# A change to a kernel

A Trainium2 kernel in Tile. Each change is traced through the code before it is run; then its result is given, and at the end why.

## The inputs

From the reference program:

~~~python
D_MODEL = 2048
BATCH = 1
SEQ = 512
DEPTH = 1
CHUNK = 64
LEFT_CHUNKS = 8
BAND = LEFT_CHUNKS + 1
D_MIX = D_MODEL
D_ATTN = D_MIX // 2
D_CONV = D_MIX - D_ATTN
HEAD_DIM = 64
N_HEADS = D_ATTN // HEAD_DIM
REL_CLIP = 256
N_REL = 2 * REL_CLIP + 1
CONV_WIDTH = 3
D_IN_PROJ = 3 * D_ATTN + 3 * D_CONV
N_GROUPS = 4
EXPERTS_PER_GROUP = 8
N_EXPERTS = N_GROUPS * EXPERTS_PER_GROUP
TOP_K_INNER = 2
D_EXPERT = 512
MOE_BLOCK = 128
EPS = 1e-6
NEG_INF = -1e30
kernel_name = "hymba_chunk_attn_shortconv_hiermoe"
_drawn_inputs = setup_inputs
def setup_inputs(seed: int = 0) -> dict:
    key = jax.random.key(seed)
    ks = jax.random.split(key, 18)
    f32 = jnp.float32
    nrm = lambda k, shape, sc: (jax.random.normal(k, shape, f32) * sc).astype(f32)
    return {
        "x": nrm(ks[0], (BATCH, SEQ, D_MODEL), 1.0),
        "norm1": 1.0 + nrm(ks[1], (DEPTH, D_MODEL), 0.02),
        "w_in": nrm(ks[2], (DEPTH, D_MODEL, D_IN_PROJ), D_MODEL ** -0.5),
        "rel_bias": nrm(ks[3], (DEPTH, N_HEADS, N_REL), 0.1),
        "conv_w": nrm(ks[4], (DEPTH, CONV_WIDTH, D_CONV), CONV_WIDTH ** -0.5),
        "g_out_attn": 1.0 + nrm(ks[5], (DEPTH, D_ATTN), 0.02),
        "g_out_conv": 1.0 + nrm(ks[6], (DEPTH, D_CONV), 0.02),
        "w_out": nrm(ks[7], (DEPTH, D_MIX, D_MODEL), D_MIX ** -0.5),
        "norm2": 1.0 + nrm(ks[8], (DEPTH, D_MODEL), 0.02),
        "w_router_group": nrm(ks[9], (DEPTH, D_MODEL, N_GROUPS), D_MODEL ** -0.5),
        "b_router_group": nrm(ks[10], (DEPTH, N_GROUPS), 0.01),
        "w_router_expert": nrm(ks[11], (DEPTH, D_MODEL, N_EXPERTS), D_MODEL ** -0.5),
        "b_router_expert": nrm(ks[12], (DEPTH, N_EXPERTS), 0.01),
        "w_gate": nrm(ks[13], (DEPTH, N_EXPERTS, D_MODEL, D_EXPERT), D_MODEL ** -0.5),
        "w_up": nrm(ks[14], (DEPTH, N_EXPERTS, D_MODEL, D_EXPERT), D_MODEL ** -0.5),
        "w_down": nrm(ks[15], (DEPTH, N_EXPERTS, D_EXPERT, D_MODEL), D_EXPERT ** -0.5),
        "norm_final": 1.0 + nrm(ks[16], (D_MODEL,), 0.02),
    }
def setup_inputs(seed=0):
    import zlib
    import numpy as np
    out = dict(_drawn_inputs(seed))
    spreads = {}
    factors = {'g_out_attn': 2.93,
     'g_out_conv': 3.88,
     'norm2': 2.875,
     'b_router_group': 6.654,
     'b_router_expert': 7.548,
     'norm_final': 2.907}
    for name, (base, spread) in spreads.items():
        noise = np.random.default_rng([zlib.crc32(name.encode()), seed]).standard_normal(out[name].shape)
        drawn = base * np.exp(spread * noise) if base else spread * noise
        out[name] = __import__('jax').numpy.asarray(drawn.astype(out[name].dtype))
    for name, factor in factors.items():
        out[name] = (out[name] * factor).astype(out[name].dtype)
    return out
~~~

## The kernel

This version passes the check below. Parts that the changes do not touch are left out, as marked.

~~~python
from contextlib import ExitStack
import numpy as np
import concourse.bass as bass
import concourse.tile as tile
from concourse import mybir
from concourse._compat import with_exitstack
from concourse.masks import make_identity
F32 = mybir.dt.float32
F32R = mybir.dt.float32r
BF = mybir.dt.bfloat16
I32 = mybir.dt.int32
AF = mybir.ActivationFunctionType
ALU = mybir.AluOpType
AX = mybir.AxisListType
PSUM = bass.MemoryType.PSUM
P = 128
S = 512
D = 2048
KT = D // P
NT = S // P
H = 16
DH = 64
NE = 32
NG = 4
EG = 8
SLOT = 64
NOV = 16
# ... lines 28 to 42 left out
def tile_hymba_moe_layer(ctx, tc, xr, xT, smalls, wr, nf, b3, wv, wt, wo, wgu, wd, out, dbg=None):
    nc = tc.nc
    dbg = dbg or {}
    def pool(stack, name, bufs=1, space=None, side="left"):
        kw = dict(name=name, bufs=bufs, reuse_waits="tile", side=side)
        if space is not None:
            kw["space"] = space
        return stack.enter_context(tc.tile_pool(**kw))
    cs = pool(ctx, "cs")
    sm = cs.tile([P, NSM], F32, name="sm")
    def smc(k):
        a, b = _OFF[k]
        return sm[:, a:b]
    ident = cs.tile([P, P], F32, name="ident")
    tri = cs.tile([P, P], BF, name="tri")
    onesb = cs.tile([P, P], BF, name="onesb")
# ... lines 59 to 62 left out
    sac = cs.tile([P, 2 * NT], F32, name="sac")
    ssq2 = cs.tile([P, NT, 4], F32, name="ssq2")
    rs2 = cs.tile([P, NT], F32, name="rs2")
    def rsqrt(dst, src, scale, w):
        nc.vector.tensor_scalar(dst, src, scale, EPS, ALU.mult, ALU.add)
        nc.gpsimd.tensor_tensor(dst, dst, mhalf[:, 0:w], ALU.pow)
# ... lines 69 to 75 left out
    dense = ExitStack()
# ... lines 77 to 129 left out
    def rstd1():
# ... lines 131 to 136 left out
        rp = psT.tile([P, S], F32, name="pst", tag="pst")
# ... lines 138 to 140 left out
    PASS = ((0, 0), (0, 1), (1, 0))
    fill = []
    def run_fill(n):
        for _ in range(min(n, len(fill))):
# ... lines 145 to 147 left out
    def proj_v(b):
        ps = [pp.tile([P, S], F32, name="pp", tag="pp") for _ in range(NT)]
        for c in range(4):
# ... lines 151 to 153 left out
            for hf in range(2):
                w = split_w(raw[:, 2 * hf:2 * hf + 2, :], [P, 2, S])
                for j in range(2):
                    kt = 4 * c + 2 * hf + j
# ... lines 158 to 165 left out
    def proj_t(hb, nfill=None):
        ps = [pp.tile([P, S], F32, name="pp", tag="pp") for _ in range(2)]
        raws = [load_w(wt[hb, c], [P, 8, 256]) for c in range(2)]
        ws = [split_w(raws[0][:, 0:4, :], [P, 4, 256])]
        for s4 in range(4):
# ... lines 171 to 174 left out
            for j in range(4):
                kt = 4 * s4 + j
# ... lines 177 to 225 left out
    def attention(g, L1, R1, R2):
        seq = []
        for c in range(2):
            ct = 2 * g + c
# ... lines 230 to 248 left out
    for g in range(4):
        L1, R1, R2 = [], [], []
        ps = proj_t(g, FR)
        for c in range(2):
            tmp = ap.tile([P, S], F32, name="tmp", tag="tmp", bufs=2)
# ... lines 254 to 261 left out
        ps = proj_t(4 + g, FR)
        drain_fill()
        for c in range(2):
            tmp = ap.tile([P, S], F32, name="tmp", tag="tmp", bufs=2)
            nc.vector.tensor_tensor(tmp, ps[c], rstdB, ALU.mult)
            for par in range(2):
                lo, hi = 64 * par, 64 * par + 64
                r1 = ap.tile([P, S], F32R, name="R1", tag="R1", bufs=4)
                r2 = ap.tile([P, S], F32R, name="R2", tag="R2", bufs=4)
                nc.scalar.copy(r1[0:64], tmp[lo:hi])
                nc.scalar.copy(r1[64:128], tmp[lo:hi])
                nc.vector.tensor_tensor(r2[0:64], tmp[lo:hi], r1[lo:hi].bitcast(F32), ALU.subtract)
                nc.vector.tensor_tensor(r2[64:128], tmp[lo:hi], r1[lo:hi].bitcast(F32), ALU.subtract)
                R1.append(r1)
                R2.append(r2)
        attention(g, L1, R1, R2)
    cw = smc("cw").rearrange("p (c w) -> p c w", c=8)
    for hb in range(4):
        us, ys = [], []
        ps = proj_t(8 + hb, FR)
        for c in range(2):
            u = ap.tile([P, S], F32, name="u", tag="u", bufs=2)
            nc.vector.tensor_tensor(u, ps[c], rstdB, ALU.mult)
            us.append(u)
        ps = proj_t(12 + hb, FR)
        for c in range(2):
            ct = 2 * hb + c
            z = ap.tile([P, S + 2], F32, name="z", tag="tmp", bufs=2)
# ... lines 290 to 292 left out
            nc.vector.tensor_tensor(cg, ps[c], rstdB, ALU.mult)
            nc.gpsimd.tensor_tensor(z[:, 2:S + 2], cg, us[c], ALU.mult)
            nc.scalar.activation(y, z[:, 2:S + 2], AF.Copy, scale=cw[:, ct, 2:3])
            nc.vector.scalar_tensor_tensor(y, z[:, 1:S + 1], cw[:, ct, 1:2], y, ALU.mult, ALU.add)
            nc.vector.scalar_tensor_tensor(y, z[:, 0:S], cw[:, ct, 0:1], y, ALU.mult, ALU.add)
            ys.append(y)
        ps = proj_t(16 + hb)
        for c in range(2):
            ct = 2 * hb + c
            bg = ap.tile([P, S], F32, name="bg", tag="pt", bufs=4)
            sq = ap.tile([P, S], F32, name="sqc", tag="pt", bufs=4)
            nc.vector.tensor_tensor(bg, ps[c], rstdB, ALU.mult)
            nc.gpsimd.tensor_tensor(CT[:, ct, :], bg, ys[c], ALU.mult)
            nc.scalar.activation(sq, CT[:, ct, :], AF.Square)
            nc.gpsimd.tensor_tensor(accC, accC, sq, ALU.add)
    attn.close()
    psA.close()
    phA.close()
    if "at" in dbg:
        nc.sync.dma_start(dbg["at"], AT)
        nc.sync.dma_start(dbg["ct"], CT)
    xp = pool(ctx, "xp")
    X = xp.tile([P, NT, D], F32, name="X")
    bt = pool(ctx, "bt")
    def load_b():
        for t in range(NT):
# ... lines 319 to 325 stand in the diff
    map_ = pool(mixAs, "map", side="right")
    mC, mA = [None] * 4, [None] * 4
    for pl, mm, nm in ((mcp, mC, "mC"), (map_, mA, "mA")):
        for c in (3, 2, 1, 0):
            mm[c] = (pl.tile([P, 2, S], F32R, name=f"{nm}h{c}"), pl.tile([P, 2, S], F32R, name=f"{nm}l{c}"))
    gout = smc("gout")
    psB = ExitStack()
    psR = pool(psB, "psR", bufs=1, space=PSUM, side="right")
    psL = pool(psB, "psL", bufs=1, space=PSUM, side="right")
    psPs = ExitStack()
    psP = pool(psPs, "psP", bufs=6, space=PSUM)
    def mix_split(src, mm, o, ct):
        g = gout[:, o + ct:o + ct + 1]
        hi, lo = (m[:, ct % 2, :] for m in mm[ct // 2])
        nc.scalar.activation(hi, src[:, ct, :], AF.Copy, scale=g)
        nc.vector.scalar_tensor_tensor(lo, src[:, ct, :], g, hi.bitcast(F32), ALU.mult, ALU.subtract)
    for ct in range(8):
        mix_split(AT, mA, 0, ct)
    def norms():
        sps = psR.tile([P, 2 * NT], F32, name="tr", tag="tr")
        for k, acc in enumerate((accA, accC)):
            for t in range(NT):
                nc.tensor.matmul(sps[:, 4 * k + t:4 * k + t + 1], acc[:, P * t:P * t + P], onesf,
                                 start=True, stop=True)
        nc.vector.tensor_copy(sac, sps)
        rsqrt(sac, sac, 1.0 / 1024, 8)
# ... lines 352 to 377 stand in the diff
    chunks = {}
    def load_e(src):
        n = nload[0]
        nload[0] += 1
        k = n if n < ONCE0 else n - ONCE0 + 100 if n < ONCE0 + 4 else (n - 4) % RING
        if k < 6:
            t = P3[:, 2048 * k:2048 * k + 2048]
        elif k >= 100:
            t = once[:, k - 100, :]
        else:
            t = er1.tile([P, 2048], F32, name="ew", tag="ew", bufs=RING - 6)
        nc.sync.dma_start(t, src)
        return t
    def prefetch(e, lo=0, hi=12):
        srcs = [wgu[e, c] for c in range(8)] + [wd[e, c] for c in range(4)]
        chunks.setdefault(e, []).extend(load_e(s) for s in srcs[lo:hi])
    def sumsq(db, t):
        junk = bt.tile([P, S], F32, name="junk", tag="junk", bufs=1)
        nc.scalar.activation(junk, X[:, t, S * db:S * db + S], AF.Square, accum_out=ssq2[:, t, db:db + 1])
    for db in range(3):
        out_half(db, 0, mA)
        out_half(db, 1, mC)
        for t in range(NT):
            sumsq(db, t)
        for q in range(4):
            kt = 4 * db + q
            tr = psR.tile([P, S], F32, name="tr", tag="tr")
            for t in range(NT):
                nc.tensor.transpose(tr[:, P * t:P * t + P], X[:, t, P * kt:P * kt + P], ident)
            xt = bt.tile([P, S], F32, name="x1T", tag="x1T", bufs=2)
            nc.scalar.copy(xt, tr)
            nc.tensor.matmul(lgp, wrr[:, kt, :], xt, start=kt == 0, stop=kt == 11)
        if db < 2:
            prefetch(0, 3 * db, 3 * db + 3)
    out_half(3, 0, mA)
    mixAs.close()
    accp = pool(ctx, "accp")
# ... lines 415 to 421 stand in the diff
    prefetch(0, 10, 12)
    prefetch(1, 0, 3)
# ... lines 424 to 519 stand in the diff
        def unit(kt):
            if kt % 4 == 0:
                box.append(psX.tile([P, 4, w], F32, name="xps", tag="gx", bufs=3))
            ps = box[-1]
            for t in range(NT):
                nc.tensor.matmul(ps[:, kt % 4, :], X[:, t, P * kt:P * kt + P], Sm[:, t, :],
                                 start=t == 0, stop=t == NT - 1)
            if kt % 4 == 3:
                nc.vector.tensor_tensor(xg[:, kt - 3:kt + 1, :], ps,
                                        g2b[:, kt - 3:kt + 1].unsqueeze(2).to_broadcast([P, 4, w]), ALU.mult)
        return xg, [lambda kt=kt: unit(kt) for kt in range(KT)]
    todo = []
    def run(n):
        for _ in range(min(n, len(todo))):
            todo.pop(0)()
    def gate_up(xg, offs, ch, nf_, pre=None):
        pss = [psX.tile([P, S], F32, name="gu", tag="gx", bufs=3) for _ in offs]
        for c in range(8):
            w = ch[c].rearrange("p (j g f) -> p j g f", j=2, g=2)
            if pre is not None:
                pre(c)
            for j in range(2):
                kt = 2 * c + j
                for o, ps in zip(offs, pss):
                    for g in range(2):
                        nc.tensor.matmul(ps[64 * g:64 * g + 64, :], xg[:, kt, o:o + SLOT], w[:, j, g, :],
                                         start=kt == 0, stop=kt == KT - 1)
            run(nf_ if isinstance(nf_, int) else nf_[c])
        return pss
    def act1(ps, rcol):
        sg = bt.tile([SLOT, S], F32, name="sg", tag="junk", bufs=1)
        a = bt.tile([SLOT, S], F32, name="a", tag="r1", bufs=1)
        nc.scalar.activation(sg, ps[0:64, :], AF.Silu, scale=rcol[0:64])
        nc.vector.scalar_tensor_tensor(a, ps[64:128, :], rcol[64:128], sg, ALU.mult, ALU.mult)
        return a
    def act2(a):
        tp = psM.tile([P, 4, SLOT], F32, name="mp", tag="cb", bufs=3)
        for f in range(4):
            nc.tensor.transpose(tp[:, f, :], a[:, P * f:P * f + P], ident[0:64, 0:64])
        aT = wk.tile([P, 4, SLOT], F32, name="aT", tag="aT", bufs=2)
        nc.scalar.copy(aT, tp)
        return aT
    def down(halves, ch, Yh, Yl, nf_, post=None):
        for db in range(4):
            w = ch[8 + db].rearrange("p (f c) -> p f c", f=4)
            for aT, wcol, r0 in halves:
                ps = psX.tile([P, 256], F32, name="dn", tag="dn", bufs=2)
# ... lines 567 to 570 left out
                for hh in range(2):
                    c0 = 512 * db + 256 * hh
                    src = ps[64 * hh:64 * hh + 64, :]
                    wc = wcol[64 * hh:64 * hh + 64]
                    nc.scalar.activation(Yh[r0:r0 + 64, c0:c0 + 256], src, AF.Copy, scale=wc)
                    nc.vector.scalar_tensor_tensor(Yl[r0:r0 + 64, c0:c0 + 256], src, wc,
                                                   Yh[r0:r0 + 64, c0:c0 + 256].bitcast(F32), ALU.mult, ALU.subtract)
            if post is not None:
                post(db)
            run(nf_)
    def gate_up_light(xg, o, ch, nf_, pre=None):
        ps = psX.tile([P, S], F32, name="gu", tag="gx", bufs=3)
        for c in range(8):
            w = ch[c].rearrange("p (j g f) -> p j g f", j=2, g=2)
            if pre is not None:
                pre(c)
            for j in range(2):
                for g in range(2):
                    r = 64 * j + 32 * g
                    nc.tensor.matmul(ps[r:r + 32, :], xg[:, 2 * c + j, o:o + 32], w[:, j, g, :],
                                     start=c == 0, stop=c == 7)
            run(nf_)
# ... lines 593 to 606 stand in the diff
            nc.tensor.transpose(tp[:, f, :], a[:, P * f:P * f + P], ident[0:32, 0:32])
        aT = wk.tile([P, 4, 32], F32, name="aTl", tag="aT", bufs=2)
        nc.scalar.copy(aT, tp)
        run(1)
        return aT
    def down_light(aT, ch, w32, Yh, Yl, r0, nf_, post=None):
        for dp in range(2):
            ps = psX.tile([P, 256], F32, name="dn", tag="dn", bufs=2)
            ws = [ch[8 + 2 * dp + b].rearrange("p (f c) -> p f c", f=4) for b in range(2)]
            for f in range(4):
                for k in range(4):
                    nc.tensor.matmul(ps[32 * k:32 * k + 32, :], aT[:, f, :],
                                     ws[k // 2][:, f, 256 * (k % 2):256 * (k % 2) + 256],
                                     start=f == 0, stop=f == 3)
            for k in range(4):
                c0 = 1024 * dp + 256 * k
                src, wc = ps[32 * k:32 * k + 32, :], w32[32 * k:32 * k + 32]
                nc.scalar.activation(Yh[r0:r0 + 32, c0:c0 + 256], src, AF.Copy, scale=wc)
                nc.vector.scalar_tensor_tensor(Yl[r0:r0 + 32, c0:c0 + 256], src, wc,
                                               Yh[r0:r0 + 32, c0:c0 + 256].bitcast(F32), ALU.mult, ALU.subtract)
            if post is not None:
# ... lines 628 to 630 left out
    def slot_t(Sm, w):
        tp = psM.tile([w, S], F32, name="mp", tag="cb", bufs=3)
        for t in range(NT):
            nc.tensor.transpose(tp[:, P * t:P * t + P], Sm[:, t, :], ident)
        ST = bt.tile([w, S], F32R, name="ST", tag="x1T", bufs=2)
        nc.vector.tensor_copy(ST, tp)
        return ST
    def comb(ST, Yh, Yl, w, t, db, base):
        sl = slice(S * db, S * db + S)
        cb = psM.tile([P, S], F32, name="cb", tag="cb", bufs=3)
        nc.tensor.matmul(cb, ST[:, P * t:P * t + P], Yh[0:w, sl], start=True, stop=False)
        nc.tensor.matmul(cb, ST[:, P * t:P * t + P], Yl[0:w, sl], start=False, stop=True)
        nc.vector.tensor_tensor(ACC[:, t, sl], base[:, t, sl], cb, ALU.add)
    def comb_units(Sm, Yh, Yl, w, base):
        box = []
        us = [lambda: box.append(slot_t(Sm, w))]
        for db in range(4):
# ... lines 648 to 660 stand in the diff
        r = rt([P, NT, 2, NE], f"rhs{k}")
        nc.vector.tensor_tensor(r[:, :, 0, :], OHk[k], wgt.unsqueeze(2).to_broadcast([P, NT, NE]), ALU.mult)
# ... lines 663 to 691 stand in the diff
    yp = pool(ctx, "yp")
    NV = NE + len(HEAVY)
    eidx, cap = smc("eidx"), smc("cap")
    key = rt([P, NE], "key", keep=True)
    rank = rt([P, NE], "rank", keep=True)
    perm = rt([P, NE], "perm", keep=True)
    npos = rt([P, NE], "npos", keep=True)
    xe = rt([P, NE], "xe", keep=True)
    xtot = rt([P, 1], "xtot", keep=True)
    ctl = rt([1, NE + 1], "ctl", I32, keep=True)
    ovi = rt([1, NOV], "ovi", I32, keep=True)
    RKv = rt([P, NT, NV], "RKv", keep=True)
    WRv = rt([P, 2, NV], "WRv", keep=True)
    W32 = rt([P, NE - LIGHT], "W32", keep=True)
    Wh = rt([P, NT, len(HEAVY), 2], "Wh", keep=True)
    ovt = None
    def sq3(ap2, a):
        return ap2.rearrange("p (a b) -> p a b", a=a)
    def pick(dst, m, row, sc, a):
        nc.vector.tensor_tensor(sc, m, row.unsqueeze(1).to_broadcast([P, a, NE]), ALU.mult)
        nc.vector.tensor_reduce(dst, sc, AX.X, ALU.add)
    def perm_matrix(m):
        nc.vector.tensor_tensor(m, rank.unsqueeze(1).to_broadcast([P, NE, NE]),
                                eidx.unsqueeze(2).to_broadcast([P, NE, NE]), ALU.is_equal)
    def order():
        ta = wk.tile([P, 2048], F32, name="ta", tag="xg", bufs=2)
        m, sc = sq3(ta[:, 0:1024], NE), sq3(ta[:, 1024:2048], NE)
        nc.vector.scalar_tensor_tensor(key, cnt, 32.0, smc("rev"), ALU.mult, ALU.add)
        nc.vector.tensor_tensor(sc, key.unsqueeze(1).to_broadcast([P, NE, NE]),
                                key.unsqueeze(2).to_broadcast([P, NE, NE]), ALU.is_gt)
        nc.vector.tensor_reduce(rank, sc, AX.X, ALU.add)
# ... lines 723 to 725 left out
        for t in range(NT):
            pick(RKv[:, t, 0:NE], m, RK[:, t, :], sc, NE)
        for k in range(2):
            pick(WRv[:, k, 0:NE], m, WR[:, k, :], sc, NE)
        for j, h in enumerate(HEAVY):
            nc.vector.tensor_scalar(RKv[:, :, NE + j:NE + j + 1], RKv[:, :, h:h + 1], -float(SLOT), None, ALU.add)
            sch = sq3(ta[:, 1024:1024 + NT * NE], NT)
            nc.vector.tensor_tensor(sch, wtok, m[:, h:h + 1, :].to_broadcast([P, NT, NE]), ALU.mult)
            nc.vector.tensor_reduce(Wh[:, :, j, 0:1], sch, AX.X, ALU.add)
            nc.vector.tensor_copy(Wh[:, :, j, 1:2], rs2.unsqueeze(2))
# ... lines 736 to 738 left out
        pick(npos, m, cnt, sc, NE)
        sc7 = ta[:, 1024:1024 + NE * 8].rearrange("p (a b) -> p a b", a=NE)
        nc.vector.tensor_tensor(npos, npos, cap, ALU.subtract)
        nc.vector.tensor_tensor(sc7, npos.unsqueeze(2).to_broadcast([P, NE, 8]),
                                smc("thr").unsqueeze(1).to_broadcast([P, NE, 8]), ALU.is_gt)
        nc.vector.tensor_reduce(xe, sc7, AX.X, ALU.add)
        nc.vector.tensor_reduce(xtot, xe, AX.X, ALU.add)
        nc.vector.tensor_copy(ctl[:, NE:NE + 1], xtot[0:1, :])
    def slot_values(dst, rkcol, vals):
        rm = bt.tile([P, NT, 2, SLOT], F32, name="rm", tag="r1", bufs=1)
        for d in range(2):
            nc.vector.tensor_tensor(rm[:, :, d, :], iota1.unsqueeze(1).to_broadcast([P, NT, SLOT]),
                                    rkcol.to_broadcast([P, NT, SLOT]), ALU.is_equal)
        lp = psM.tile([P, 2], F32, name="mp", tag="cb", bufs=3)
        for t in range(NT):
            nc.tensor.matmul(lp, rm[:, t, :, :], vals[:, t, :], start=t == 0, stop=t == NT - 1)
        nc.vector.tensor_copy(dst, lp)
    def ytile():
        Yh = yp.tile([P, D], F32R, name="Yh", tag="Yh", bufs=1)
        Yl = yp.tile([P, D], F32R, name="Yl", tag="Yl", bufs=1)
# ... lines 759 to 765 stand in the diff
        cmp = sq3(ta[:, 0:1024], NE)
        EO, df = sq3(ta[:, 1024:1536], NOV), sq3(ta[:, 1536:2048], NOV)
        ge, mo = sq3(tb[:, 0:512], NOV), sq3(tb[:, 512:1024], NOV)
        st, ob, eo, wp = tb[:, 1024:1056], tb[:, 1056:1072], tb[:, 1072:1088], tb[:, 1088:1120]
        sc = sq3(tb[:, 0:1024], NE)
        nc.vector.tensor_tensor(cmp, eidx.unsqueeze(1).to_broadcast([P, NE, NE]),
                                eidx.unsqueeze(2).to_broadcast([P, NE, NE]), ALU.is_lt)
        pick(st, cmp, xe, cmp, NE)
        oi = eidx[:, 0:NOV].unsqueeze(2).to_broadcast([P, NOV, NE])
        nc.vector.tensor_tensor(df, oi, st.unsqueeze(1).to_broadcast([P, NOV, NE]), ALU.subtract)
        nc.vector.tensor_tensor(EO, df, xe.unsqueeze(1).to_broadcast([P, NOV, NE]), ALU.is_lt)
        nc.vector.tensor_scalar(ge, df, 0.0, None, ALU.is_ge)
        nc.vector.tensor_tensor(EO, EO, ge, ALU.mult)
        nc.vector.scalar_tensor_tensor(df, df, float(SLOT), cap.unsqueeze(1).to_broadcast([P, NOV, NE]),
                                       ALU.mult, ALU.add)
        nc.vector.tensor_tensor(df, df, EO, ALU.mult)
        nc.vector.tensor_reduce(ob, df, AX.X, ALU.add)
        pick(eo, EO, perm, df, NOV)
        nc.vector.tensor_copy(ovi, eo[0:1, :])
        for t in range(NT):
            pick(RKo[:, t, :], EO, RKv[:, t, 0:NE], mo, NOV)
            nc.vector.tensor_tensor(RKo[:, t, :], RKo[:, t, :], ob, ALU.subtract)
        perm_matrix(cmp)
        for t in range(NT):
            pick(wp, cmp, wtok[:, t, :], sc, NE)
            pick(Wo[:, t, :], EO, wp, mo, NOV)
    def overflow_block():
        e = nc.sync.value_load(ovi[0:1, 0:1], min_val=0, max_val=NE - 1)
        RKo, Wo, tmp = (sq3(ovt[:, k, :], NT) for k in range(3))
        rhs_o = sq3(ovt[:, 3, 0:2 * NT], NT)
        So = select(RKo[:, :, 0:1], 1)
        xo, us = gather_units(So, SLOT)
# ... lines 798 to 800 left out
        nc.vector.tensor_copy(rhs_o[:, :, 1:2], rs2.unsqueeze(2))
        wro = wk.tile([P, 2], F32, name="wro", tag="wro", bufs=1)
        slot_values(wro, RKo[:, :, 0:1], rhs_o)
        ch = [load_e(wgu[bass.ds(e, 1), c].rearrange("o p f -> (o p) f")) for c in range(8)]
        ps, = gate_up(xo, (0,), ch, 0)
# ... lines 806 to 809 left out
        for u in comb_units(So, Yh, Yl, SLOT, ACC):
            u()
        for arr in (RKo, Wo):
            nc.vector.tensor_copy(tmp[:, :, 0:NOV - 1], arr[:, :, 1:NOV])
            nc.vector.tensor_copy(arr[:, :, 0:NOV - 1], tmp[:, :, 0:NOV - 1])
        tmpi = wk.tile([1, NOV], I32, name="shi", tag="shi", bufs=1)
        nc.vector.tensor_copy(tmpi[:, 0:NOV - 1], ovi[:, 1:NOV])
        nc.vector.tensor_copy(ovi[:, 0:NOV - 1], tmpi[:, 0:NOV - 1])
    def overflow():
        nblk = nc.values_load(ctl[0:1, NE:NE + 1], min_val=0, max_val=NOV - 1,
# ... lines 820 to 835 left out
    def pump(n):
        used[0] += n
        while nload[0] < 12 * len(loads):
# ... lines 839 to 849 left out
            src = wgu[e, c] if c < 8 else wd[e, c - 8]
# ... lines 851 to 860 left out
    def rcol(c):
# ... lines 862 to 864 left out
    def rows(p):
        n = len(units[p])
        Sm = select(vcols(units[p]), n, P // n)
# ... lines 868 to 870 left out
    def step(p):
        nonlocal cur, prev, nfb
        c0, c1 = units[p][:2]
        Sm, xg, gu_ = cur
        cur = None
# ... lines 876 to 879 left out
        if p and not last and not late(p + 1):
            cur = rows(p + 1)
            todo.extend(cur[2])
        Yh, Yl = ytile()
        pre = None
        if p and late(p):
            def pre(c):
                if c % 2 == 0:
                    for u in gu_[2 * c:2 * c + 4]:
                        u()
        if len(units[p]) == 4:
            for i, c in enumerate(units[p]):
                ps = gate_up_light(xg, 32 * i, chunks[c], 1, None if i else pre)
                pump(8)
                aT = act_light(ps, rcol(c))
                down_light(aT, chunks[c], W32[:, c - LIGHT:c - LIGHT + 1], Yh, Yl, 32 * i, 1)
                pump(4)
        elif heavy:
            ps0, ps1 = gate_up(xg, (0, SLOT), chunks[c0], 2)
            pump(8)
            run(1)
            aTs = [act2(act1(ps, rcol(c))) for ps, c in ((ps0, c0), (ps1, c1))]
            down([(aTs[0], wcol(c0), 0), (aTs[1], wcol(c1), SLOT)], chunks[c0], Yh, Yl, 0)
            pump(4)
        else:
            if p == 0:
                ps = ps_first
            else:
                ps, = gate_up(xg, (0,), chunks[c0], (2, 2, 2, 2, 2, 2, 1, 1), pre)
            pump(8)
            if p:
                run(5)
                aT = act2(act1(ps, rcol(c0)))
            else:
                aT = act2(act1(ps, WR[:, 1, 0:1]))
                order()
                cur = rows(1)
                todo.extend(cur[2])
            down([(aT, wcol(c0) if p else WR[:, 0, 0:1], 0)], chunks[c0], Yh, Yl, 1 if p else 0)
            pump(4)
            if last:
                run(len(todo))
                nfb = wk.tile([P, D], F32, name="nfb", tag="xg", bufs=2)
                nc.scalar.dma_start(nfb, nf.to_broadcast([P, D]))
                ST = slot_t(Sm, 2 * SLOT)
            ps, = gate_up(xg, (SLOT,), chunks[c1], (1, 1, 1, 1, 1, 1, 1, 0) if p else 2)
            pump(8)
            run(len(todo))
            aT = act2(act1(ps, rcol(c1)))
            def finish(db):
                for t in range(NT):
                    comb(ST, Yh, Yl, 2 * SLOT, t, db, ACC)
                    sumsq_f(t, db)
            down([(aT, wcol(c1), SLOT)], chunks[c1], Yh, Yl, 0, finish if last else None)
            pump(4)
# ... lines 935 to 949 stand in the diff
    for t in range(NT):
        nc.vector.scalar_tensor_tensor(ACC[:, t, :], ACC[:, t, :], rsf[:, t:t + 1], nfb, ALU.mult, ALU.mult)
        nc.sync.dma_start(out[:, t, :], ACC[:, t, :])
def _layout(inputs):
    f = np.float32
    g = {k: np.asarray(v) for k, v in inputs.items()}
    x = g["x"][0]
    A = {}
    A["xr"] = x.reshape(NT, P, D).transpose(1, 0, 2)
    A["xT"] = x.T.reshape(KT, P, S).transpose(1, 0, 2)
    def col(v):
        return v.reshape(-1, P).T
    rb = np.concatenate([g["b_router_group"][0], g["b_router_expert"][0]])
    cst = {
        "g1": col(g["norm1"][0]),
        "gout": np.concatenate([col(g["g_out_attn"][0]), col(g["g_out_conv"][0])], axis=1),
        "g2": col(g["norm2"][0]),
        "cw": g["conv_w"][0].reshape(3, 8, P).transpose(2, 1, 0).reshape(P, 24),
        "rb": np.broadcast_to(rb, (P, 36)),
        "iota1": np.broadcast_to(np.arange(1, 65, dtype=f), (P, 64)),
        "desc": np.broadcast_to(np.arange(8, 0, -1, dtype=f), (P, 8)),
# ... lines 971 to 976 left out
    A["smalls"] = np.concatenate([cst[k] for k, _ in _COLS], axis=1)
    wr = np.concatenate([g["w_router_group"][0], g["w_router_expert"][0], np.zeros((D, 28), f)], axis=1)
    A["wr"] = wr.reshape(KT, P, 64).transpose(1, 0, 2)
    A["nf"] = g["norm_final"].reshape(1, D)
# ... lines 981 to 992 left out
    A["wd"] = g["w_down"][0].reshape(NE, 4, P, 4, S).transpose(0, 3, 2, 1, 4).reshape(NE, 4, P, D)
    return {k: np.ascontiguousarray(v, dtype=v.dtype) for k, v in A.items()}
_INS = ["xr", "xT", "smalls", "wr", "nf", "b3", "wv", "wt", "wo", "wgu", "wd"]
def kernel(**inputs):
# ... lines 997 to 1002 left out
    for name in _INS:
        a = A[name]
        arrays[f"in_{name}_dram"] = a
        args.append(nc.dram_tensor(f"in_{name}_dram", a.shape, mybir.dt.from_np(a.dtype), kind="ExternalInput").ap())
    args.append(nc.dram_tensor("out_0_dram", (P, NT, D), F32, kind="ExternalOutput").ap())
# ... lines 1008 to 1012 left out
~~~

## The check

Each version is built for the chip and then run in the instruction-level simulator with its race detector on. The run must end, and the outputs must be finite and agree with the reference within bounds. A version can fail by a data race, a semaphore race, a deadlock, NaN or inf, wrong values, a read of memory that it has not written, or a refusal by the build. The simulator fills memory that was never written with NaN and refuses most reads of bytes that still belong to an earlier tile. Tile gives a tile its slot at its first write; tiles of one tag take their slots in the order in which the code first writes them, while other ready work may be reordered; a deadlock over slots is found when the kernel is built.

## Change 1, to the kernel above

~~~diff
--- before.py
+++ after.py
@@ -319,7 +319,7 @@
             nc.sync.dma_start(X[:, t, :], xr[:, t, :])
         nc.sync.dma_start(wrr, wr)
         nc.vector.tensor_tensor(wrr, wrr, smc("g2").unsqueeze(2).to_broadcast([P, KT, 64]), ALU.mult)
-    wrr = bt.tile([P, KT, 64], F32, name="wrr", tag="wrr", bufs=1)
+    wrr = pool(dense, "wrrp", side="right").tile([P, KT, 64], F32, name="wrr", tag="wrr", bufs=1)
     mixCs = ExitStack()
     mcp = pool(mixCs, "mcp", side="right")
     mixAs = ExitStack()
@@ -352,26 +352,37 @@
         for ct in range(8):
             mix_split(CT, mC, 8, ct)
     lgp = psL.tile([64, S], F32, name="lgp", tag="lg")
-    def out_half(db, k, m):
+    def out_half(db, k, m, tail=None):
         ps = [psP.tile([P, S], F32, name="po", tag="po") for _ in range(NT)]
         raws = [load_w(wo[db, 2 * k + c], [P, 4, S]) for c in range(2)]
         ws = [split_w(raws[0][:, 0:2, :], [P, 2, S])]
+        def prods(t, ct):
+            for n, (a, bb) in enumerate(PASS):
+                nc.tensor.matmul(ps[t], m[ct // 2][a][:, ct % 2, P * t:P * t + P], ws[ct // 2][bb][:, ct % 2, :],
+                                 start=ct == 0 and n == 0, stop=ct == 7 and n == 2)
+        def add(t):
+            xs = X[:, t, S * db:S * db + S]
+            nc.vector.scalar_tensor_tensor(xs, ps[t], sac[:, 4 * k + t:4 * k + t + 1], xs, ALU.mult, ALU.add)
         for s2 in range(4):
             if s2 < 3:
                 o = 2 * ((s2 + 1) % 2)
                 ws.append(split_w(raws[(s2 + 1) // 2][:, o:o + 2, :], [P, 2, S]))
-            for j in range(2):
-                ct = 2 * s2 + j
-                for t in range(NT):
-                    for n, (a, bb) in enumerate(PASS):
-                        nc.tensor.matmul(ps[t], m[ct // 2][a][:, ct % 2, P * t:P * t + P], ws[s2][bb][:, j, :],
-                                         start=ct == 0 and n == 0, stop=ct == 7 and n == 2)
+            if tail is None or s2 < 2:
+                for ct in (2 * s2, 2 * s2 + 1):
+                    for t in range(NT):
+                        prods(t, ct)
             if db == 0 and k == 0 and s2 == 0:
                 norms()
                 load_b()
         for t in range(NT):
-            xs = X[:, t, S * db:S * db + S]
-            nc.vector.scalar_tensor_tensor(xs, ps[t], sac[:, 4 * k + t:4 * k + t + 1], xs, ALU.mult, ALU.add)
+            if tail is not None:
+                prods(t, 4)
+                prods(t, 5)
+                tail(t, 0)
+                prods(t, 6)
+                prods(t, 7)
+                tail(t, 1)
+            add(t)
     er1 = None
     once = None
     nload = [0]
@@ -415,7 +426,60 @@
     ACC = accp.tile([P, NT, D], F32, name="ACC")
     once = ACC
     prefetch(0, 6, 10)
-    out_half(3, 1, mC)
+    rp = pool(ctx, "rp")
+    lgT = bt.tile([64, S], F32, name="lgT", tag="r1", bufs=1)
+    nc.scalar.copy(lgT, lgp)
+    lps = psR.tile([P, NT, 64], F32, name="lps", tag="tr")
+    lg = rp.tile([P, NT, 36], F32, name="lg")
+    gsel = rp.tile([P, NT, 4], F32, name="gsel")
+    oo = [rp.tile([P, NT, 8], F32, name=f"o{k}") for k in range(2)]
+    mm = [rp.tile([P, NT], F32, name=f"m{k}") for k in range(3)]
+    OH = rp.tile([P, NT, NE], BF, name="OH")
+    xts = {}
+    def x1_rows(t):
+        sumsq(3, t)
+        nc.vector.tensor_reduce(rs2[:, t:t + 1], ssq2[:, t, :], AX.X, ALU.add)
+        rsqrt(rs2[:, t:t + 1], rs2[:, t:t + 1], 1.0 / D, 1)
+        tr = psP.tile([P, 4, P], F32, name="tr3", tag="po")
+        for q in range(4):
+            nc.tensor.transpose(tr[:, q, :], X[:, t, P * (12 + q):P * (13 + q)], ident)
+        xts[t] = bt.tile([P, 4, P], F32, name="x1T", tag="x1T", bufs=2)
+        nc.vector.tensor_copy(xts[t][:, 0:2, :], tr[:, 0:2, :])
+        nc.scalar.copy(xts[t][:, 2:4, :], tr[:, 2:4, :])
+    def first_max(o, m, src, n):
+        v = rp.tile([P, 1], F32, name="v", tag="v", bufs=4)
+        nc.vector.tensor_reduce(m, src, AX.X, ALU.max)
+        nc.vector.scalar_tensor_tensor(o, src, m, smc("desc")[:, 8 - n:8], ALU.is_equal, ALU.mult)
+        nc.vector.tensor_reduce(v, o, AX.X, ALU.max)
+        nc.vector.tensor_scalar(o, o, v, None, ALU.is_equal)
+    def route(t):
+        nc.tensor.matmul(lps[:, t, :], lgT[:, P * t:P * t + P], ident[0:64, 0:64], start=True, stop=False)
+        for q in range(4):
+            nc.tensor.matmul(lps[:, t, :], xts[t][:, q, :], wrr[:, 12 + q, :], start=False, stop=q == 3)
+        l = lg[:, t, :]
+        nc.vector.scalar_tensor_tensor(l, lps[:, t, 0:36], rs2[:, t:t + 1], smc("rb"), ALU.mult, ALU.add)
+        gs, o1, o2 = gsel[:, t, :], oo[0][:, t, :], oo[1][:, t, :]
+        first_max(gs, mm[0][:, t:t + 1], l[:, 0:4], 4)
+        em = rp.tile([P, 4, 8], F32, name="em", tag="em", bufs=2)
+        es = rp.tile([P, 2, 8], F32, name="es", tag="es", bufs=2)
+        nc.vector.tensor_tensor(em, l[:, 4:36].rearrange("p (g e) -> p g e", g=4),
+                                gs.unsqueeze(2).to_broadcast([P, 4, 8]), ALU.mult)
+        nc.vector.tensor_reduce(es[:, 0, :], em.rearrange("p g e -> p e g"), AX.X, ALU.add)
+        first_max(o1, mm[1][:, t:t + 1], es[:, 0, :], 8)
+        nc.vector.scalar_tensor_tensor(es[:, 1, :], o1, -3e38, es[:, 0, :], ALU.mult, ALU.add)
+        first_max(o2, mm[2][:, t:t + 1], es[:, 1, :], 8)
+        ob = rp.tile([P, 8], F32, name="ob", tag="ob", bufs=2)
+        nc.vector.tensor_tensor(ob, o1, o2, ALU.add)
+        nc.vector.tensor_tensor(OH[:, t, :].rearrange("p (g e) -> p g e", g=4),
+                                gs.unsqueeze(2).to_broadcast([P, 4, 8]),
+                                ob.unsqueeze(1).to_broadcast([P, 4, 8]), ALU.mult)
+    def tail(t, h):
+        if t:
+            (route if h else x1_rows)(t - 1)
+    with tc.manual_schedule(engines={mybir.EngineType.PE}):
+        out_half(3, 1, mC, tail)
+        x1_rows(NT - 1)
+        route(NT - 1)
     mixCs.close()
     dense.close()
     er1 = pool(ctx, "er1", side="right")
@@ -424,96 +488,63 @@
     wk = pool(ctx, "wk")
     rstack = ExitStack()
     rtp = pool(rstack, "rtp")
-    lgT = rtp.tile([64, S], F32, name="lgT")
-    nc.scalar.copy(lgT, lgp)
-    lg3 = psP.tile([64, S], F32, name="lg3", tag="po")
-    for t in range(NT):
-        tr = psP.tile([P, 4, P], F32, name="tr3", tag="po")
-        for q in range(4):
-            nc.tensor.transpose(tr[:, q, :], X[:, t, P * (12 + q):P * (13 + q)], ident)
-        xt = bt.tile([P, 4, P], F32, name="x1T", tag="x1T", bufs=2)
-        sumsq(3, t)
-        if t < 2:
-            sq_last = nc.scalar.copy(xt, tr)
-        else:
-            nc.vector.tensor_copy(xt, tr)
-        for q in range(4):
-            nc.tensor.matmul(lg3[:, P * t:P * t + P], wrr[:, 12 + q, :], xt[:, q, :],
-                             start=q == 0, stop=q == 3)
-        nc.vector.tensor_tensor(lgT[:, P * t:P * t + P], lgT[:, P * t:P * t + P], lg3[:, P * t:P * t + P], ALU.add)
     psPs.close()
+    psX = pool(ctx, "psX", space=PSUM)
+    if "lg" in dbg:
+        nc.sync.dma_start(dbg["lg"], lg)
     def rt(shape, name, dt=F32, keep=False):
         return (wk if keep else rtp).tile(shape, dt, name=name)
-    lps = psR.tile([P, NT, 64], F32, name="tr", tag="tr")
-    for t in range(NT):
-        nc.tensor.transpose(lps[:, t, :], lgT[:, P * t:P * t + P], ident[0:64, 0:64])
-    nc.vector.tensor_reduce(rs2, ssq2, AX.X, ALU.add)
-    rsqrt(rs2, rs2, 1.0 / D, NT)
-    lg = rt([P, NT, 36], "lg")
-    for t in range(NT):
-        nc.vector.scalar_tensor_tensor(lg[:, t, :], lps[:, t, 0:36], rs2[:, t:t + 1], smc("rb"), ALU.mult, ALU.add)
-    if "lg" in dbg:
-        nc.sync.dma_start(dbg["lg"], lg)
-    def first_max(src, n, nm):
-        m = rt([P, NT], nm + "m")
-        o = rt([P, NT, n], nm + "o")
-        d = smc("desc")[:, 8 - n:8].unsqueeze(1).to_broadcast([P, NT, n])
-        v = rt([P, NT], nm + "v")
-        nc.vector.tensor_reduce(m, src, AX.X, ALU.max)
-        nc.vector.tensor_tensor(o, src, m.unsqueeze(2).to_broadcast([P, NT, n]), ALU.is_equal)
-        nc.vector.tensor_tensor(o, o, d, ALU.mult)
-        nc.vector.tensor_reduce(v, o, AX.X, ALU.max)
-        nc.vector.tensor_tensor(o, o, v.unsqueeze(2).to_broadcast([P, NT, n]), ALU.is_equal)
-        return o, m
-    gl = lg[:, :, 0:4]
-    gsel, gm = first_max(gl, 4, "g")
-    gd = rt([P, NT, 4], "gd")
-    gs = rt([P, NT], "gs")
-    nc.vector.tensor_tensor(gd, gl, gm.unsqueeze(2).to_broadcast([P, NT, 4]), ALU.subtract)
-    nc.scalar.activation(gd, gd, AF.Exp)
-    nc.vector.tensor_reduce(gs, gd, AX.X, ALU.add)
-    em = rt([P, NT, 4, 8], "em")
-    es = rt([P, NT, 8], "es")
-    nc.vector.tensor_tensor(em, lg[:, :, 4:36].rearrange("p t (g e) -> p t g e", g=4),
-                            gsel.unsqueeze(3).to_broadcast([P, NT, 4, 8]), ALU.mult)
-    nc.vector.tensor_reduce(es, em.rearrange("p t g e -> p t e g"), AX.X, ALU.add)
-    o1, m1 = first_max(es, 8, "a")
-    es2 = rt([P, NT, 8], "es2")
-    nc.vector.scalar_tensor_tensor(es2, o1, -3e38, es, ALU.mult, ALU.add)
-    o2, m2 = first_max(es2, 8, "b")
-    w1 = rt([P, NT], "w1")
-    w2 = rt([P, NT], "w2")
-    nc.vector.tensor_tensor(w2, m2, m1, ALU.subtract)
-    nc.scalar.activation(w2, w2, AF.Exp)
-    nc.vector.scalar_tensor_tensor(w1, w2, 1.0, gs, ALU.add, ALU.mult)
-    nc.vector.reciprocal(w1, w1)
-    nc.vector.tensor_tensor(w2, w2, w1, ALU.mult)
-    OHk = []
-    for k, o in enumerate((o1, o2)):
-        oh = rt([P, NT, 4, 8], f"oh{k}")
-        nc.vector.tensor_tensor(oh, gsel.unsqueeze(3).to_broadcast([P, NT, 4, 8]),
-                                o.unsqueeze(2).to_broadcast([P, NT, 4, 8]), ALU.mult)
-        OHk.append(oh.rearrange("p t g e -> p t (g e)"))
-    OH = rt([P, NT, NE], "OH", BF)
-    nc.vector.tensor_tensor(OH, OHk[0], OHk[1], ALU.add)
-    rkp = psL.tile([P, NT, NE], F32, name="rkp", tag="lg")
-    nc.tensor.matmul(rkp, tri, OH, start=True, stop=False)
-    for t in range(NT - 1):
-        nc.tensor.matmul(rkp[:, t + 1:NT, :], onesb, OH[:, t:t + 1, :].to_broadcast([P, NT - 1 - t, NE]),
-                         start=False, stop=t == NT - 2)
-    rk = rt([P, NT, NE], "rk")
-    RK = rt([P, NT, NE], "RK", keep=True)
-    nc.vector.tensor_copy(rk, rkp)
-    nc.vector.scalar_tensor_tensor(RK, rk, 1.0, OH, ALU.add, ALU.mult)
     iota1 = smc("iota1")
     g2b = smc("g2")
-    psX = pool(ctx, "psX", space=PSUM)
     def select(rkcols, n, w=SLOT):
         Sm = wk.tile([P, NT, n * w], F32, name="Sm", tag="Sm", bufs=2)
         nc.vector.tensor_tensor(Sm.rearrange("p t (e s) -> p t e s", e=n),
                                 iota1[:, 0:w].unsqueeze(1).unsqueeze(1).to_broadcast([P, NT, n, w]),
                                 rkcols.unsqueeze(3).to_broadcast([P, NT, n, w]), ALU.is_equal)
         return Sm
+    rkp = psL.tile([P, NT, NE], F32, name="rkp", tag="lg")
+    RK = rt([P, NT, NE], "RK", keep=True)
+    Sm = wk.tile([P, NT, 2 * SLOT], F32, name="Sm", tag="Sm", bufs=2)
+    xg = wk.tile([P, KT, 2 * SLOT], F32, name="xg", tag="xg", bufs=2)
+    def first_gather(pss, k0, t):
+        for i, ps in enumerate(pss):
+            for q in range(4):
+                kt = k0 + 4 * i + q
+                nc.tensor.matmul(ps[:, q, :], X[:, t, P * kt:P * kt + P], Sm[:, t, :],
+                                 start=t == 0 and q == 0, stop=t == NT - 1 and q == 3)
+            if t == NT - 1:
+                kt = k0 + 4 * i
+                nc.vector.tensor_tensor(xg[:, kt:kt + 4, :], ps,
+                                        g2b[:, kt:kt + 4].unsqueeze(2).to_broadcast([P, 4, P]), ALU.mult)
+    with tc.manual_schedule(engines={mybir.EngineType.PE}):
+        xps = [psX.tile([P, 4, P], F32, name="xps", tag="gx", bufs=3) for _ in range(2)]
+        for t in range(NT):
+            for u in range(t):
+                nc.tensor.matmul(rkp[:, t, :], onesb, OH[:, u, :], start=u == 0, stop=False)
+            nc.tensor.matmul(rkp[:, t, :], tri, OH[:, t, :], start=t == 0, stop=True)
+            nc.vector.scalar_tensor_tensor(RK[:, t, :], rkp[:, t, :], 1.0, OH[:, t, :], ALU.add, ALU.mult)
+            nc.vector.tensor_tensor(Sm[:, t, :].rearrange("p (e s) -> p e s", e=2),
+                                    iota1.unsqueeze(1).to_broadcast([P, 2, SLOT]),
+                                    RK[:, t, 0:2].unsqueeze(2).to_broadcast([P, 2, SLOT]), ALU.is_equal)
+            first_gather(xps, 0, t)
+    gs = rt([P, NT], "gs")
+    gd = rt([P, NT, 4], "gd")
+    w1 = rt([P, NT], "w1")
+    w2 = rt([P, NT], "w2")
+    nc.vector.tensor_tensor(gd, lg[:, :, 0:4], mm[0].unsqueeze(2).to_broadcast([P, NT, 4]), ALU.subtract)
+    nc.scalar.activation(gd, gd, AF.Exp)
+    nc.vector.tensor_reduce(gs, gd, AX.X, ALU.add)
+    nc.vector.tensor_tensor(w2, mm[2], mm[1], ALU.subtract)
+    nc.scalar.activation(w2, w2, AF.Exp)
+    nc.vector.scalar_tensor_tensor(w1, w2, 1.0, gs, ALU.add, ALU.mult)
+    nc.vector.reciprocal(w1, w1)
+    nc.vector.tensor_tensor(w2, w2, w1, ALU.mult)
+    OHk = []
+    for k, o in enumerate(oo):
+        oh = rt([P, NT, 4, 8], f"oh{k}")
+        nc.vector.tensor_tensor(oh, gsel.unsqueeze(3).to_broadcast([P, NT, 4, 8]),
+                                o.unsqueeze(2).to_broadcast([P, NT, 4, 8]), ALU.mult)
+        OHk.append(oh.rearrange("p t g e -> p t (g e)"))
     def gather_units(Sm, w):
         xg = wk.tile([P, KT, w], F32, name="xg", tag="xg", bufs=2)
         box = []
@@ -593,14 +624,13 @@
         return ps
     def act_light(ps, rcol):
         g2 = bt.tile([SLOT, S], F32, name="g2t", tag="x1T", bufs=2)
-        gs_ = bt.tile([32, 2, S], F32, name="gsum", tag="wrr", bufs=1)
         sg = bt.tile([32, S], F32, name="sg", tag="junk", bufs=1)
         a = bt.tile([32, S], F32, name="a", tag="r1", bufs=1)
         nc.scalar.copy(g2, ps[64:128, :])
-        nc.vector.tensor_tensor(gs_[:, 0, :], ps[0:32, :], g2[0:32, :], ALU.add)
-        nc.vector.tensor_tensor(gs_[:, 1, :], ps[32:64, :], g2[32:64, :], ALU.add)
-        nc.scalar.activation(sg, gs_[:, 0, :], AF.Silu, scale=rcol[0:32])
-        nc.vector.scalar_tensor_tensor(a, gs_[:, 1, :], rcol[0:32], sg, ALU.mult, ALU.mult)
+        nc.vector.tensor_tensor(sg, ps[0:32, :], g2[0:32, :], ALU.add)
+        nc.vector.tensor_tensor(a, ps[32:64, :], g2[32:64, :], ALU.add)
+        nc.scalar.activation(sg, sg, AF.Silu, scale=rcol[0:32])
+        nc.vector.scalar_tensor_tensor(a, a, rcol[0:32], sg, ALU.mult, ALU.mult)
         tp = psM.tile([P, 4, 32], F32, name="mp", tag="cb", bufs=3)
         run(2)
         for f in range(4):
@@ -648,13 +678,6 @@
             for t in range(NT):
                 us.append(lambda t=t, db=db: comb(box[0], Yh, Yl, w, t, db, base))
         return us
-    Sm = select(RK[:, :, 0:2], 2)
-    xg, gu_ = gather_units(Sm, 2 * SLOT)
-    def first(c):
-        if c % 2 == 0:
-            for u in gu_[2 * c:2 * c + 4]:
-                u()
-    ps_first, = gate_up(xg, (0,), chunks[0], 0, first)
     wtok = rt([P, NT, NE], "wtok", keep=True)
     rhs = []
     for k, wgt in enumerate((w1, w2)):
@@ -663,29 +686,42 @@
         nc.vector.tensor_tensor(r[:, :, 1, :], OHk[k], rs2.unsqueeze(2).to_broadcast([P, NT, NE]), ALU.mult)
         rhs.append(r)
     nc.vector.tensor_tensor(wtok, rhs[0][:, :, 0, :], rhs[1][:, :, 0, :], ALU.add)
-    lps2 = psR.tile([P, 2, NE], F32, name="tr", tag="tr")
-    for k in range(2):
-        tmp = rt([P, NT, NE], f"rt{k}")
-        rr = rt([P, NT], f"rr{k}")
-        nc.vector.tensor_tensor(tmp, OHk[k], RK, ALU.mult)
-        nc.vector.tensor_reduce(rr, tmp, AX.X, ALU.add)
-        rm = rtp.tile([P, NT, 2, SLOT], F32, name="rm", tag="rm", bufs=1)
-        for d in range(2):
-            nc.vector.tensor_tensor(rm[:, :, d, :], iota1.unsqueeze(1).to_broadcast([P, NT, SLOT]),
-                                    rr.unsqueeze(2).to_broadcast([P, NT, SLOT]), ALU.is_equal)
-        for t in range(NT):
-            nc.tensor.matmul(lps2, rm[:, t, :, :], rhs[k][:, t, :, :],
-                             start=k == 0 and t == 0, stop=k == 1 and t == NT - 1)
     WR = rt([P, 2, NE], "WR", keep=True)
-    nc.vector.tensor_copy(WR, lps2)
+    cnt = rt([P, NE], "cnt", keep=True)
+    def counts():
+        cntp = psL.tile([P, NE], F32, name="cntp", tag="lg")
+        for t in range(NT):
+            nc.tensor.matmul(cntp, onesb, OH[:, t, :], start=t == 0, stop=t == NT - 1)
+        nc.vector.tensor_copy(cnt, cntp)
+    def slots():
+        lps2 = psR.tile([P, 2, NE], F32, name="tr", tag="tr")
+        for k in range(2):
+            tmp = rt([P, NT, NE], f"rt{k}")
+            rr = rt([P, NT], f"rr{k}")
+            nc.vector.tensor_tensor(tmp, OHk[k], RK, ALU.mult)
+            nc.vector.tensor_reduce(rr, tmp, AX.X, ALU.add)
+            rm = rtp.tile([P, NT, 2, SLOT], F32, name="rm", tag="rm", bufs=1)
+            for d in range(2):
+                nc.vector.tensor_tensor(rm[:, :, d, :], iota1.unsqueeze(1).to_broadcast([P, NT, SLOT]),
+                                        rr.unsqueeze(2).to_broadcast([P, NT, SLOT]), ALU.is_equal)
+            for t in range(NT):
+                nc.tensor.matmul(lps2, rm[:, t, :, :], rhs[k][:, t, :, :],
+                                 start=k == 0 and t == 0, stop=k == 1 and t == NT - 1)
+        nc.vector.tensor_copy(WR, lps2)
+    def first(c):
+        if c in (2, 4):
+            ps = psX.tile([P, 4, P], F32, name="xps", tag="gx", bufs=3)
+            for t in range(NT):
+                first_gather([ps], 4 * c // 2 + 4, t)
+        if c == 1:
+            counts()
+        if c == 5:
+            slots()
+    with tc.manual_schedule(engines={mybir.EngineType.PE}):
+        ps_first, = gate_up(xg, (0,), chunks[0], 0, first)
     if "wrd" in dbg:
         nc.sync.dma_start(dbg["wrd"], WR)
         nc.sync.dma_start(dbg["RK"], RK)
-    cntp = psL.tile([P, NE], F32, name="cntp", tag="lg")
-    for t in range(NT):
-        nc.tensor.matmul(cntp, onesb, OH[:, t, :], start=t == 0, stop=t == NT - 1)
-    cnt = rt([P, NE], "cnt", keep=True)
-    nc.vector.tensor_copy(cnt, cntp)
     rstack.close()
     psB.close()
     psM = pool(ctx, "psM", space=PSUM, side="right")
@@ -759,7 +795,7 @@
         return Yh, Yl
     def overflow_tables():
         nonlocal ovt
-        ovt = bt.tile([P, 4, NT * NOV], F32, name="ovt", tag="wrr", bufs=1)
+        ovt = bt.tile([P, 4, NT * NOV], F32, name="ovt", tag="ovt", bufs=1)
         RKo, Wo = (sq3(ovt[:, k, :], NT) for k in range(2))
         ta = yp.tile([P, D], F32, name="ta", tag="Yh", bufs=1)
         tb = yp.tile([P, D], F32, name="tb", tag="Yl", bufs=1)
@@ -935,15 +971,12 @@
         run(len(todo))
         if not last:
             prev = (Sm, Yh, Yl)
-    cur = (Sm, xg, gu_)
+    cur = (Sm, xg, [])
     for p in range(len(units)):
         if cur is None:
             cur = rows(p)
-        if p == 0:
+        with tc.manual_schedule(engines={mybir.EngineType.PE}):
             step(p)
-        else:
-            with tc.manual_schedule(engines={mybir.EngineType.PE}):
-                step(p)
     overflow()
     nc.vector.tensor_reduce(rsf, ssf, AX.X, ALU.add)
     rsqrt(rsf, rsf, 1.0 / D, NT)
~~~

### Trace

**Step 1: the hunks in order.**
- `wrr` (4096 B per partition) moves from `bt` to a right-side pool in `dense`.
- `out_half` gains `tail`: products for ct 4..7 are issued per token block, with calls between them.
- New pool `rp` holds `lg`, `gsel`, `oo`, `mm`, `OH` and small temporaries. `lgT` takes `bt` tag `r1`. `lps` (psR `tr`) is filled per t, and tr3 tiles use psP `po`.
- The old router block goes (`lg3`, whole-tile `first_max`, `rk`, `sq_last`). `psX` opens right after `psPs.close()`.
- `rkp`, `RK`, `Sm` and the first gather run per t. `xps` uses `gx`, with `start` only at t==0 and q==0.
- `act_light` drops `gs_` and works in place in `sg` and `a`.
- `counts` and `slots` run inside the first `gate_up`.
- `ovt` gets its own tag. `cur` carries an empty unit list, and step 0 becomes PE-manual.

**Step 2: does wrr live long enough?** `load_b` writes it at db 0, k 0. Its last read is `wrr[:, 12 + q, :]` in `route(3)`, before `mixCs.close()` and `dense.close()`. On the right side it opens before `mcp` and `map`, and these close in reverse. The other pools of `dense` are left out.

**Step 3: space.** `bt` loses 4096 B and gains `ovt`, 4·64·4 = 1024 B. `dense` gains 4096 B. `rp` adds 576+64+256+48+256 B plus under 1 KiB of temporaries. While dense is open, growth is about 1 KiB before `rp` and under 3 KiB after it. At that time ACC (32 KiB) stands where `map_` (4·2·4096 B = 32 KiB) stood. After dense closes the total shrinks. The full total cannot be formed, so a small risk remains.

**Step 4: out_half with tail.** At s2=0 and 1, ct 0..3 run for all t. `ws[2]` is appended at s2=1 and `ws[3]` at s2=2, so both exist before the t loop. `prods(t, 4)` reads `ws[2][..][:, 0, :]` and `prods(t, 7)` reads `ws[3][..][:, 1, :]`. Start occurs only at ct 0, n 0, and stop at ct 7, n 2. Each `ps[t]` has its own bank, so no other start clears it. Two split pairs are live at once, as in the old one-ahead order; split_w's buffer count is left out.

**Step 5: does x1_rows read X before its add?** At t=0, `tail` does nothing and `add(0)` follows. At t=1, after `prods(1, 5)`, `x1_rows(0)` transposes X[:, 0, 1536:2048], already updated by `add(0)`. At t=3 it is `x1_rows(2)` and `route(2)`. The calls after the loop do row 3, following `add(3)`. Every block is served once. `po` has six slots: four `ps` and two for tr3. tr3(2) needs a slot freed by the copies of tr3(0) or by `add(0)`, both earlier in the code. No cycle forms.

**Step 6: two readers of tr's bank.** `nc.vector.tensor_copy(xts[t][:, 0:2, :], tr[:, 0:2, :])` and `nc.scalar.copy(...2:4...)` read one bank. The Trainium skill's PSUM page says a ScalarE read beside a VectorE read collides even at disjoint columns. Both accesses are on one tile, however, and Tile serializes any same-bank pair of two engines within a tensor. No collision follows.

**Step 7: lps.** Its slot in `tr` is free once the last xt copy is done. `route(0)` starts with K=64: lgT [64,128] against ident [64,64], giving [128,64]. Four K=128 products add [tokens,64]. `route(1)`'s start clears bits over the whole bank, but block 0 is complete and its data stays. The vector read of `lps[:, t, 0:36]` is ordered against the next write. `lgT` is written from `lgp` after kt 11, so kt 0..11 plus 12..15 make all sixteen.

**Step 8: routing maths.** `first_max` forms (src==m)·desc, takes its maximum, and compares. For n=4, desc is 4,3,2,1, so the first of tied maxima wins, as before. `es[:, 0, :]` is written before `es[:, 1, :]`. `m` and `v` are [P,1] fp32 scalars. `OH` receives 0 or 1, exact in bf16. `rs2[:, t]` sums four ssq2 columns; db 0..2 were written earlier and column 3 just before. All SBUF operands start at partition 0.

**Step 9: rkp bits.** t=0: tri with start. t=1: onesb·OH0 with start, then tri adding. t=3: onesb on 0, 1, 2, then tri. Each group finishes before the next start in its bank, and PE order is manual. RK = (rkp+1)·OH equals the old value. `lgp`'s slot is freed by the lgT copy.

**Step 10: the gather with one start per bank.** An xps tile is 4·128·4 = 2048 B, one bank. At t=0, q=0 the start clears the bank; q=1..3 without start meet clear bits and overwrite. At t=1 all four add, and likewise to t=3. Could q=1 run ahead of q=0? `tc.manual_schedule(engines={PE})` covers both this loop and `gate_up(..., first)`, and matmuls complete in order, so no. Only q=3 carries stop, and last_mm has no effect on the bits.

**Step 11: coverage of xg.** The two xps give kt 0..7. `first(2)` gives k0 = 8 and `first(4)` gives k0 = 12. `gate_up` reads kt 8 at c=4 and kt 12 at c=6, so each is written earlier. In `gx` (3): xps0, xps1, gu; then the c=2 and c=4 tiles reuse slots freed by the vector multiplies. gu stays until `act1`. The five psX banks fit beside psR and psL; psM's three come after `psB.close()`.

**Step 12: counts and slots.** `cntp` needs rkp's slot, freed by the four RK reads. `lps2` needs lps released, done by the lg ops. `rm` has one buffer: the k=1 write waits for four k=0 matmuls already issued. The inputs w1, w2, rhs and RK need no later PE work. WR and cnt are written before step 0 and `order()`.

**Step 13: step 0 under manual order.** `ta` takes the second `xg` slot, and rows(1)'s xg follows when `order()` finishes. Gather units run inside the second `gate_up`, and each wait looks back in code order. pump's body is left out; its calls stand after the reads they count, unchanged. `cur`'s empty list fits, since `gu_` is shown used only when p is nonzero.

**Step 14: act_light.** `sg` = ps[0:32]+g2[0:32] and `a` = ps[32:64]+g2[32:64], each with one PSUM input and one SBUF input. The in-place Silu and multiply match indices exactly. rcol, sg and a start at partition 0. `lgT` on `r1` is dead before `a`.

**Step 15: removed names.** `sq_last`, `gl` and `rk` have no printed later reader; left-out lines could hold one of them. `mm` is rebound after its loop, and `rp` inside `rstd1` is local.

**Step 16: weighing.** No printed line yields a fault. The riskiest new access is q=1..3 of `first_gather` without its own start, closed by `start=t == 0 and q == 0` under the manual PE order. What remains is space while dense is open, or a hidden use of `sq_last`. The forecast is a pass.

Verdict before the run: it passes the check (chance of passing: 80 in 100).

### Result

The version passed the check.

## Why change 1 passed

A near version deadlocked:

~~~text
DeadlockException: Deadlock detected!
Tile Sm_7325 (needed by I-7326, InstTensorTensor from kernel.py::501) is waiting for a slot of tag 'Sm' (without tag= or offset=, a tile's tag is its name) of pool 'wk' (bufs=2); all of that tag's slots are held by Sm_6123, Sm_6380.
Tile gsum_6473 (needed by I-6477, InstTensorTensor from kernel.py::630) is waiting for a slot of tag 'x1T' of pool 'bt' (bufs=2); all of that tag's slots are held by ST_6395, g2t_6472.
[cut]
~~~

From that version to this one:

~~~diff
--- before.py
+++ after.py
@@ -511,5 +511,6 @@
             for q in range(4):
                 kt = k0 + 4 * i + q
-                nc.tensor.matmul(ps[:, q, :], X[:, t, P * kt:P * kt + P], Sm[:, t, :], start=t == 0, stop=t == NT - 1)
+                nc.tensor.matmul(ps[:, q, :], X[:, t, P * kt:P * kt + P], Sm[:, t, :],
+                                 start=t == 0 and q == 0, stop=t == NT - 1 and q == 3)
             if t == NT - 1:
                 kt = k0 + 4 * i
@@ -624,11 +625,10 @@
     def act_light(ps, rcol):
         g2 = bt.tile([SLOT, S], F32, name="g2t", tag="x1T", bufs=2)
-        gs_ = bt.tile([32, S], F32, name="gsum", tag="x1T", bufs=2)
         sg = bt.tile([32, S], F32, name="sg", tag="junk", bufs=1)
         a = bt.tile([32, S], F32, name="a", tag="r1", bufs=1)
         nc.scalar.copy(g2, ps[64:128, :])
-        nc.vector.tensor_tensor(gs_, ps[0:32, :], g2[0:32, :], ALU.add)
+        nc.vector.tensor_tensor(sg, ps[0:32, :], g2[0:32, :], ALU.add)
         nc.vector.tensor_tensor(a, ps[32:64, :], g2[32:64, :], ALU.add)
-        nc.scalar.activation(sg, gs_, AF.Silu, scale=rcol[0:32])
+        nc.scalar.activation(sg, sg, AF.Silu, scale=rcol[0:32])
         nc.vector.scalar_tensor_tensor(a, a, rcol[0:32], sg, ALU.mult, ALU.mult)
         tp = psM.tile([P, 4, 32], F32, name="mp", tag="cb", bufs=3)
~~~

The place where the near version stopped is `act_light`, which here loses its separate `gs_` tile. The other hunk changes only `start` and `stop` flags in `first_gather`, which hold no slot, so it plays no part in the deadlock. Its sums need a home that does not wait on a tile released later. Here they go into the outputs: `nc.vector.tensor_tensor(sg, ps[0:32, :], g2[0:32, :], ALU.add)`, then an in-place Silu. So `act_light` takes one `x1T` slot, for `g2`, and the slot-transpose tile `ST` may keep the other.

The near version put `gsum` on tag `x1T` with `bufs=2`. Its message names the holders, `ST_6395` and `g2t_6472`, while `gsum_6473` waits. `g2t` is released only after both adds that read it, and the first of these is the one that writes `gsum`, so it waits on itself. `ST` is read by the `comb` matmuls queued in `todo`. Likely the remaining ones stand after `act_light`'s transposes in the manual PE order; those need `a`, which needs `gsum`. The wait on `Sm_7325` is likely downstream.

The rule comes from the message and the given slot rule: a tile needs a free slot of its tag at its first write. In the kernel before the change `gs_` had tag `wrr`, so it did not compete with `ST`.

On a chip. No chip run of this version is shown, and a pass in the simulator leaves that open.

The trace in hindsight. Step 14 decides the case only in part: it checks operands and in-place indices of `act_light`, but not who holds the slots of `x1T` and `junk`. The trace never counts `ST` beside `g2t` on the two `x1T` slots, which is where the near version stopped. Step 16 ranked another access as riskiest, the `start` flag of `first_gather`; the other hunk changes exactly that flag, and with `start=t == 0` for every q each later start would have cleared the bits of the earlier blocks in the bank. The pass settles the space doubt of steps 3 and 16 and the hidden use of `sq_last` in steps 15 and 16. Steps 2, 3, 4, 13 and 15 rested in part on left-out lines: the other pools of `dense`, `split_w`'s buffers, `pump`'s body and possible readers of removed names.

To carry over. When a change moves or removes a scratch tile in a helper that runs under a manual PE order, list every tile of the tag it uses at that point, including one still read by queued units, and compare with `bufs`.
